# A change to a kernel

A Trainium2 kernel in raw Bass for eight cores. Each change is traced through the code before it is run; then its result is given, and at the end why.

## The inputs

From the reference program:

~~~python
D_MODEL = 1024
BATCH = 4
SEQ = 4096
DEPTH = 1
MEM_LEN = 256
D_MIX = D_MODEL
D_DIFF = D_MIX // 2
D_HGRN = D_MIX // 4
D_XMEM = D_MIX // 4
H_DIFF = 4
DH_DIFF = D_DIFF // (2 * H_DIFF)
H_HGRN = 4
DK_HGRN = D_HGRN // H_HGRN
H_XMEM = 4
DH_XMEM = D_XMEM // H_XMEM
D_IN_PROJ = 3 * D_DIFF + 5 * D_HGRN + D_XMEM
Q_BLOCK = 128
HGRN_CHUNK = 16
N_EXPERTS = 32
TOP_K = 4
D_EXPERT = D_MODEL
SWIGLU_ALPHA = 1.702
SWIGLU_LIMIT = 7.0
MOE_BLOCK = 256
NORM_EPS = 1e-5
def setup_inputs(seed: int = 0) -> dict:
    key = jax.random.key(seed)
    ks = jax.random.split(key, 24)
    nrm = lambda k, shape, sc: jax.random.normal(k, shape, jnp.float32) * sc
    beta = (8.0 * DEPTH) ** -0.25
    L = DEPTH
    return {
        "x": nrm(ks[0], (BATCH, SEQ, D_MODEL), 1.0),
        "mem": nrm(ks[1], (BATCH, MEM_LEN, D_MODEL), 1.0),
        "w_in": nrm(ks[2], (L, D_MODEL, D_IN_PROJ), D_MODEL ** -0.5),
        "lam_q1": nrm(ks[3], (L, DH_DIFF), 0.1),
        "lam_k1": nrm(ks[4], (L, DH_DIFF), 0.1),
        "lam_q2": nrm(ks[5], (L, DH_DIFF), 0.1),
        "lam_k2": nrm(ks[6], (L, DH_DIFF), 0.1),
        "diff_norm_w": 1.0 + nrm(ks[7], (L, 2 * DH_DIFF), 0.01),
        "hgrn_lb_fwd": nrm(ks[8], (L + 1, D_HGRN), 1.0),
        "hgrn_lb_bwd": nrm(ks[9], (L + 1, D_HGRN), 1.0),
        "hgrn_norm_w": 1.0 + nrm(ks[10], (L, D_HGRN), 0.01),
        "w_mem_kv": nrm(ks[11], (L, D_MODEL, 2 * D_XMEM), D_MODEL ** -0.5),
        "w_o": nrm(ks[12], (L, D_MIX, D_MODEL), D_MIX ** -0.5 * beta),
        "ln1_g": 1.0 + nrm(ks[13], (L, D_MODEL), 0.01),
        "ln1_b": nrm(ks[14], (L, D_MODEL), 0.01),
        "router_w": nrm(ks[15], (L, D_MODEL, N_EXPERTS), D_MODEL ** -0.5),
        "router_b": nrm(ks[16], (L, N_EXPERTS), 0.01),
        "w_gate_up": nrm(ks[17], (L, N_EXPERTS, D_MODEL, 2 * D_EXPERT), D_MODEL ** -0.5),
        "b_gate_up": nrm(ks[18], (L, N_EXPERTS, 2 * D_EXPERT), 0.01),
        "w_down": nrm(ks[19], (L, N_EXPERTS, D_EXPERT, D_MODEL), D_EXPERT ** -0.5 * beta),
        "b_down": nrm(ks[20], (L, N_EXPERTS, D_MODEL), 0.01),
        "ln2_g": 1.0 + nrm(ks[21], (L, D_MODEL), 0.01),
        "ln2_b": nrm(ks[22], (L, D_MODEL), 0.01),
    }
~~~

## The kernel

This version passes the check below. Parts that the changes do not touch are left out, as marked.

~~~python
import numpy as np
import concourse.bass as bass
import concourse.mybir as mybir
from concourse.bass_utils import run_bass_kernel_spmd
F32 = mybir.dt.float32
BF16 = mybir.dt.bfloat16
I32 = mybir.dt.int32
ALU = mybir.AluOpType
AF = mybir.ActivationFunctionType
AX = mybir.AxisListType
NCORES = 8
CAP = 384
NEXP = 32
# ... lines 14 to 18 left out
class Sig:
# ... lines 20 to 22 left out
        self.known = table.setdefault(name, {})
        self.final = bool(self.known)
    def up(self, key, by=1):
        self.n += by
        self.known[key] = self.n
        return self.sem, by
    def of(self, key):
        return self.sem, (self.known[key] if self.final else 1)
class Mem:
    def __init__(self, nc, base=16512, limit=229376 - 256):
        self.nc, self.at, self.limit, self.n = nc, base, limit, 0
    def new(self, name, shape, dtype):
        self.at = (self.at + 63) // 64 * 64
        size = int(np.prod(shape[1:])) * SIZE[dtype]
        assert self.at + size <= self.limit, f"SBUF overflow at {name}: {self.at + size}"
        self.n += 1
        t = self.nc.alloc_sbuf_tensor_at(f"{name}_{self.n}", list(shape), dtype, offset=self.at)
        self.at += size
        return t.ap()
def bc(ap, axis, shape):
    return ap.unsqueeze(axis).broadcast_to(list(shape))
class K:
    pass
def declare(nc):
    k = K()
    def din(name, shape, dt=F32):
        return nc.dram_tensor(name, list(shape), dt, kind="ExternalInput").ap()
# ... lines 50 to 64 left out
    k.w_gu = din("w_gu", [NEXP, 1024, 2048])
    k.b_gu = din("b_gu", [128, NEXP * 16])
    k.w_dn = din("w_dn", [NEXP, 1024, 1024])
    k.b_dn = din("b_dn", [NEXP, 1024])
    k.cst = din("cst", [128, 1024])
    k.augk_d = din("augk", [4, 8192])
# ... lines 71 to 78 stand in the diff
    return k
def stage_hgrn(nc, k, A, T):
    B0, B1, B2, B3, B4, B5, B6, B7 = k.B
    B2b = B2.bitcast(BF16)
    cst_f = k.cst_f
    MA, MB = cst_f[:, 0:128], cst_f[:, 128:256]
    ident_b = k.cst_b[:, 512:640]
# ... lines 86 to 94 left out
    gate = A.new("gate", [128, 2, 2048], BF16)
# ... lines 96 to 103 left out
    at = [A.new(f"at{i}", [128, 2, 32], F32) for i in range(2)]
# ... lines 105 to 114 left out
    def sig(name):
        return Sig(nc, "h_" + name, T)
# ... lines 117 to 120 left out
    vz, vg, vkt, vv, vq, vs, vA, vo, vfin = (sig(n) for n in ("vz", "vg", "vkt", "vv", "vq", "vs", "vA", "vo", "vfin"))
# ... lines 122 to 135 left out
    def left(n):
        s, kind, hp, _ = proj[n]
# ... lines 138 to 142 left out
    with nc.Block() as block:
        @block.sync
        def _(sp):
            sp.dma_start(out=k.cst_f, in_=k.cst).then_inc(*d_cst.up(0, 16))
            sp.dma_start(out=lb.rearrange("p r h -> p (r h)"), in_=k.lbp).then_inc(*d_lb.up(0, 16))
            sp.dma_start(out=hnw_t, in_=k.hnw).then_inc(*d_hnw.up(0, 16))
        @block.gpsimd
        def _(pool):
# ... lines 151 to 156 left out
            pool.dma_start(out=k.cst_b, in_=k.cst).then_inc(*d_cstb.up(0, 16))
# ... lines 158 to 168 left out
        def _(pe):
            def project(s, kinds):
                t = steps[s][0]
                xb = xTb[t % 2]
                for n, (ps, kind, hp, col) in enumerate(proj):
                    if ps != s or kind not in kinds:
                        continue
                    bk = (B0, B1)[n % 2]
# ... lines 177 to 187 left out
                    else:
# ... lines 189 to 191 left out
                        i.then_inc(*pp.up((s, kind, hp)))
# ... lines 193 to 224 left out
            def scores(s, half):
# ... lines 226 to 243 left out
                i.then_inc(*pA.up((s, half)))
# ... lines 245 to 289 left out
            pe.wait_ge(*vz.of("o1"))
            for r in range(8):
# ... lines 292 to 294 left out
                pe.matmul((B0, B1)[r % 2], lhsT=ones2, rhs=fin_sq[r % 2], start=True, stop=True).then_inc(*pn.up(r))
        @block.scalar
        def _(act):
            act.wait_ge(*vz.of("sub"))
            act.activation(out=lb[:, 0:4:2, :], in_=lb[:, 0:4:2, :], func=AF.Exp).then_inc(*ag.up("lb"))
            def out_copy(s, hp):
# ... lines 301 to 304 left out
                act.activation(out=oacc[:, hp, t0:t0 + 512], in_=B3, func=AF.Copy).then_inc(*ao.up((s, hp)))
            def decays(s, hp):
# ... lines 307 to 309 left out
                else:
                    act.wait_ge(*vz.of("ab"))
# ... lines 312 to 314 left out
                act.activation(out=Ab[:, :, 1:33], in_=bc(a, 1, [128, 64, 32]), func=AF.Copy).then_inc(*aab.up((s, hp)))
            def chunk_copy(s, hp):
# ... lines 317 to 319 left out
                for r in range(4):
                    c0 = 1 + 8 * r if fwd(s) else 25 - 8 * r
                    act.activation(out=Ub[hp][:, :, c0:c0 + 8], in_=(B4, B5, B6, B7)[r].rearrange("p (d n) -> p d n", n=8),
                                   func=AF.Copy).then_inc(*au.up((s, hp, r)))
            def states_out(s, hp):
# ... lines 325 to 329 left out
                act.activation(out=flat(Sb[hp]), in_=flat(Sc[hp]), func=AF.Copy).then_inc(*asb.up((s, hp)))
            def gate_a(s):
                t = steps[s][0]
                if s:
                    act.wait_ge(*vg.of((s - 1, "kk")))
                    if own(s - 1) and fwd(s - 1):
                        act.wait_ge(*aq.of((s - 1, "gate")))
                        act.wait_ge(*vq.of((s - 1, "q")))
                if fwd(s):
                    for hp in range(2):
                        act.wait_ge(*pp.of((s, "f", hp)))
                        act.activation(out=X[:, hp, :], in_=bank_of(s, "f", hp), func=AF.Exp).then_inc(*ag.up((s, "e", hp)))
                else:
                    if s == 8:
                        act.wait_ge(*vq.of((7, "b", 1)))
                    act.activation(out=X, in_=st_hfB[:, :, (t - 4) * 512:(t - 3) * 512], func=AF.Exp).then_inc(*ag.up((s, "e", 1)))
                act.wait_ge(*ag.of((s, "e", 1)))
                act.activation(out=X, in_=X, func=AF.Ln, bias=1.0).then_inc(*ag.up((s, "l")))
                act.wait_ge(*ag.of((s, "l")))
                act.activation(out=X, in_=X, func=AF.Exp, scale=-1.0).then_inc(*ag.up((s, "s")))
# ... lines 350 to 616 left out
def stage_kv(nc, k, A, T):
    B0, B1, B2, B3, B4, B5, B6, B7 = k.B
# ... lines 619 to 635 left out
    def sig(name):
        return Sig(nc, "k_" + name, T)
# ... lines 638 to 646 left out
    with nc.Block() as block:
# ... lines 648 to 668 left out
        def _(sp):
            sp.dma_start(out=lamraw, in_=k.lamv.unsqueeze(0).broadcast_to([128, 4, 64])).then_inc(*d_lam.up(0, 16))
            sp.dma_start(out=dnw_t, in_=k.dnw.broadcast_to([128, 128])).then_inc(*d_dnw.up(0, 16))
        @block.tensor
        def _(pe):
            pe.wait_ge(*k.d_wA.of(7))
            for tt in range(8):
                xb = xTa[tt % 2]
                pe.wait_ge(*d_x[tt % 2].of(tt))
                for g, (gt, kind, idx, col) in enumerate(groups):
                    if gt != tt:
                        continue
                    bk = fm_banks[g % 4]
# ... lines 682 to 686 left out
                for j in range(4):
                    t = tt * 4 + j
                    bk = tm_banks[t % 4]
# ... lines 690 to 709 left out
        def _(act):
            act.wait_ge(*vl.of("r1"))
            act.activation(out=lam_t[:, 1:3], in_=lam_t[:, 1:3], func=AF.Exp).then_inc(*al.up(0))
            for g, (tt, kind, idx, col) in enumerate(groups):
# ... lines 714 to 721 left out
                act.activation(out=out, in_=fm_banks[g % 4], func=AF.Copy).then_inc(*afm.up(g))
            for cc in range(2):
                act.wait_ge(*pm.of(("k", cc)))
                act.activation(out=k.mkT[:, cc, :], in_=fm_banks[(NG + cc) % 4][:, 0:256], func=AF.Copy).then_inc(*am.up(("k", cc)))
        @block.vector
        def _(v):
            v.wait_ge(*d_lam.of(0))
            v.tensor_tensor(out=lamtmp[:, 0, :], in0=lamraw[:, 0, :], in1=lamraw[:, 1, :], op=ALU.mult).then_inc(*vl.up("m0"))
            v.tensor_tensor(out=lamtmp[:, 1, :], in0=lamraw[:, 2, :], in1=lamraw[:, 3, :], op=ALU.mult).then_inc(*vl.up("m1"))
            v.wait_ge(*vl.of("m1"))
            v.reduce_sum(out=lam_t[:, 1:2], in_=lamtmp[:, 0, :], axis=AX.X).then_inc(*vl.up("r0"))
            v.reduce_sum(out=lam_t[:, 2:3], in_=lamtmp[:, 1, :], axis=AX.X).then_inc(*vl.up("r1"))
            v.memset(k.Vx[:, :, :, 128:129], 1.0).then_inc(*vc.up("vx"))
            v.memset(k.mvx[:, :, :, 64:65], 1.0).then_inc(*vc.up("mvx"))
            for h in range(4):
                v.tensor_scalar(out=k.eye8[:, h, :], in0=k.cst_b[:, 512:640], scalar1=8.0 * SLOPES[h], scalar2=None,
                                op0=ALU.mult).then_inc(*vc.up(("eye", h)))
# ... lines 739 to 745 left out
            v.tensor_scalar(out=lam_t[:, 0:1], in0=lam_t[:, 0:1], scalar1=-0.2, scalar2=None, op0=ALU.add).then_inc(*vl.up("lam"))
            v.wait_ge(*d_dnw.of(0))
            v.tensor_scalar(out=dnw_t, in0=dnw_t, scalar1=0.8, scalar2=None, op0=ALU.mult).then_inc(*vl.up("dnw"))
            for mb in range(2):
                v.wait_ge(*pm.of(("v", mb)))
                v.tensor_copy(out=k.mvx[:, mb, :, 0:64], in_=tm_banks[mb][:, 0:256].rearrange("p (h d) -> p h d", h=4),
                              ).then_inc(*vc.up(("mv", mb)))
def stage_attention(nc, k, A, T):
    P = k.P
    Vx, lam_t, dnw_t, oT = k.Vx, k.lam_t, k.dnw_t, k.oT
    A.at = k.wmark
    Pt = [A.new(f"Pt{i}", [128, 2, 2, 256], BF16) for i in range(4)]
    of = [A.new(f"of{i}", [128, 2, 4, 128], F32) for i in range(2)]
# ... lines 759 to 765 left out
    def sig(name):
        return Sig(nc, "a_" + name, T)
    ps, pv, pt, ar, vz, vo, vsq, vc = (sig(n) for n in ("ps", "pv", "pt", "ar", "vz", "vo", "vsq", "vc"))
# ... lines 769 to 785 left out
    with nc.Block() as block:
        @block.tensor
        def _(pe):
            def scores(n):
# ... lines 790 to 800 left out
                else:
                    q0 = 2048 + q * 256
                    for x, kb in enumerate(what):
                        ks, k0 = slice(kb * 128, (kb + 1) * 128), kb * 128
                        cs = slice(x * 256, (x + 1) * 256)
# ... lines 806 to 820 left out
            def outputs(n):
                g, q, h, what, first, last = slots[n]
                Og = O[g % 2]
                if first and g >= 2:
                    pe.wait_ge(*vo.of(g - 2))
# ... lines 826 to 846 left out
        def _(act):
            def norm(q):
                r = ss[q % 2]
                act.wait_ge(*vsq.of((q, 3)))
                act.activation(out=r, in_=r, func=AF.Ln, bias=k.eps_t, scale=1.0 / 128).then_inc(*ar.up((q, 0)))
                act.wait_ge(*ar.of((q, 0)))
                act.activation(out=r, in_=r, func=AF.Exp, scale=-0.5).then_inc(*ar.up((q, 1)))
            for n in range(N):
# ... lines 855 to 859 left out
                act.activation(out=Pt[n % 4][:, :, 0:w, :], in_=S[n % 2].rearrange("p (m x t) -> p m x t", m=2, x=2)[:, :, 0:w, :],
                               func=AF.Exp, scale=0.125).then_inc(*pt.up(n))
# ... lines 862 to 865 left out
        def _(v):
# ... lines 867 to 873 left out
            for n in range(N):
# ... lines 875 to 878 left out
                if g >= 2:
                    v.wait_ge(*vo.of(g - 2))
                v.wait_ge(*pv.of(n))
                if h == "m":
                    for j in range(2):
                        v.reciprocal(out=r[:, j, :], in_=Og[j][:, 64:260:65]).then_inc(*vz.up((g, j)))
                    v.wait_ge(*vz.of((g, 1)))
# ... lines 886 to 889 left out
                    i.then_inc(*vo.up(g))
# ... lines 891 to 893 left out
                for j in range(2):
                    v.reciprocal(out=r[:, j, 0:2], in_=Og[j][:, 128:258:129]).then_inc(*vz.up((g, j)))
                v.wait_ge(*vz.of((g, 1)))
                v.tensor_scalar(out=r[:, :, 1:2], in0=r[:, :, 1:2], scalar1=lam_t[:, 0:1], scalar2=None, op0=ALU.mult,
                                ).then_inc(*vz.up((g, "lam")))
                v.wait_ge(*vz.of((g, "lam")))
                if g:
                    v.wait_ge(*vo.of(g - 1))
                for j in range(2):
                    v.tensor_scalar(out=tt_[:, j, :], in0=Og[j][:, 129:257], scalar1=r[:, j, 1:2], scalar2=None, op0=ALU.mult,
                                    ).then_inc(*vz.up((g, "t", j)))
                if q >= 2:
                    v.wait_ge(*vc.of((q - 2, 1, 3)))
                for j in range(2):
                    v.wait_ge(*vz.of((g, "t", j)))
                    i = v.scalar_tensor_tensor(out=of[q % 2][:, j, h, :], in0=Og[j][:, 0:128], scalar=r[:, j, 0:1],
                                               in1=tt_[:, j, :], op0=ALU.mult, op1=ALU.add)
                i.then_inc(*vo.up(g))
                v.wait_ge(*vo.of(g))
# ... lines 913 to 915 left out
                v.tensor_tensor(out=scr, in0=o, in1=o, op=ALU.mult).then_inc(*vz.up((g, "sq")))
                v.wait_ge(*vz.of((g, "sq")))
                v.reduce_sum(out=ss[q % 2][:, :, h], in_=scr, axis=AX.X).then_inc(*vsq.up((q, h)))
            results(7)
def layer_norm_dve(v, act_rs, own, key, t, bst, mv, g, b):
    v.bn_stats(out=bst[:, 0, :], in_=t[:, 0:512]).then_inc(*own.up((key, "s0")))
    v.bn_stats(out=bst[:, 1, :], in_=t[:, 512:1024]).then_inc(*own.up((key, "s1")))
    v.wait_ge(*own.of((key, "s1")))
    v.bn_aggr(out=mv[:, 0:2], in_=bst).then_inc(*own.up((key, "mv")))
    v.wait_ge(*act_rs.of((key, 1)))
    v.tensor_scalar(out=t, in0=t, scalar1=mv[:, 0:1], scalar2=mv[:, 2:3], op0=ALU.subtract, op1=ALU.mult,
                    ).then_inc(*own.up((key, "n")))
    v.wait_ge(*own.of((key, "n")))
    v.tensor_tensor(out=t, in0=t, in1=g, op=ALU.mult).then_inc(*own.up((key, "g")))
    v.wait_ge(*own.of((key, "g")))
    v.tensor_tensor(out=t, in0=t, in1=b, op=ALU.add).then_inc(*own.up((key, "ln")))
def layer_norm_act(act, act_rs, vector, key, mv, eps):
    act.wait_ge(*vector.of((key, "mv")))
    act.activation(out=mv[:, 2:3], in_=mv[:, 1:2], func=AF.Ln, bias=eps, scale=1.0).then_inc(*act_rs.up((key, 0)))
    act.wait_ge(*act_rs.of((key, 0)))
    act.activation(out=mv[:, 2:3], in_=mv[:, 2:3], func=AF.Exp, scale=-0.5).then_inc(*act_rs.up((key, 1)))
def stage_route(nc, k, A, T):
    B0, B1, B2, B3, B4, B5, B6, B7 = k.B
    ident_f, ident_b = k.cst_f[:, 512:640], k.cst_b[:, 512:640]
    B2b = B2.bitcast(BF16)
    ecap = k.cst_f[:, 904:936]
    tri_b, ones_b = k.cst_b[:, 640:768], k.cst_b[:, 776:904]
    wo = A.new("wo", [128, 8, 1024], BF16)
    catT = [A.new(f"catT{i}", [128, 6, 128], BF16) for i in range(2)]
    lnt = A.new("lnt", [128, 4, 1024], F32)
    rw = A.new("rw", [128, 8, 32], F32)
    rb = A.new("rb", [128, 32], F32)
# ... lines 948 to 954 stand in the diff
             "mv": A.new(f"mv{i}", [128, 4], F32), "mskb": A.new(f"mskb{i}", [128, 32], BF16)}
        for nm, w in (("lg", 32), ("v8", 8), ("negv0", 1), ("e4", 4), ("s4", 2), ("msk", 32), ("eg", 32),
# ... lines 957 to 966 stand in the diff
    po, ptr, plg, prk, pto = sig("po"), sig("ptr"), sig("plg"), sig("prk"), sig("pto")
    act_, arm, ahb, aht, aeg = sig("act"), sig("arm"), sig("ahb"), sig("aht"), sig("aeg")
    v_, zp = sig("v"), sig("zp")
    with nc.Block() as block:
        @block.gpsimd
        def _(pool):
            for c in range(8):
                pool.dma_start(out=wo[:, c, :], in_=k.w_o[c * 128:(c + 1) * 128, :]).then_inc(*d_w.up(c, 16))
            pool.memset(zpad, 0.0).then_inc(*zp.up(0))
            bound = pool.to_reg(NEXP * CAP - 1)
            pool.wait_ge(*d_z.of(NEXP - 1))
            for ti in range(16):
                pool.wait_ge(*ahb.of(ti))
                for j in range(4):
                    pool.wait_ge(*v_.of((ti, "slot", j)))
                    pool.indirect_dma_start(
                        out=k.Xs, out_offset=bass.IndirectOffsetOnAxis(ap=k.tokslot[:, ti * 4 + j:ti * 4 + j + 1], axis=0),
                        in_=hb[ti % 2], in_offset=None, bounds_check=bound, oob_is_err=False,
                    ).then_inc(*d_sc[ti % 2][j].up(ti, 16))
            for i in range(2):
                for j in range(4):
                    pool.wait_ge(*d_sc[i][j].of(14 + i))
        @block.sync
        def _(sp):
            sp.dma_start(out=lnt, in_=k.lnp.unsqueeze(0).broadcast_to([128, 4, 1024])).then_inc(*d_c.up("ln", 16))
# ... lines 992 to 997 stand in the diff
            for ti in range(17):
                if ti < 16:
                    if ti >= 2:
                        sp.wait_ge(*v_.of((ti - 2, "z", 1)))
                    sp.dma_start(out=xt[ti % 2], in_=k.x_own[ti * 128:(ti + 1) * 128, :]).then_inc(*d_x[ti % 2].up(ti, 16))
                if ti:
                    sp.wait_ge(*v_.of((ti - 1, "ln")))
                    sp.dma_start(out=k.Hf[(ti - 1) * 128:ti * 128, :], in_=zt[(ti - 1) % 2],
# ... lines 1006 to 1011 stand in the diff
                if ti:
                    pe.wait_ge(*act_.of(ti - 1))
                for c in range(6):
                    i = pe.transpose(out=B2b[:, c * 128:(c + 1) * 128], in_=k.oT[:, ti, c * 128:(c + 1) * 128], identity=ident_b)
                i.then_inc(*pto.up(ti))
            pe.wait_ge(*d_c.of("rb"))
            turn(0)
            pe.wait_ge(*d_w.of(7))
            for ti in range(16):
                t0 = ti * 128
                pe.wait_ge(*act_.of(ti))
                for half in range(2):
                    bk = (B0, B1)[half]
                    cs = slice(half * 512, (half + 1) * 512)
                    if ti:
                        pe.wait_ge(*v_.of((ti - 1, "z", half)))
                    for c in range(8):
                        lhsT = k.ohg[:, c - 4, t0:t0 + 128] if c in (4, 5) else catT[ti % 2][:, c if c < 4 else c - 2, :]
                        i = pe.matmul(bk, lhsT=lhsT, rhs=wo[:, c, cs], start=(c == 0), stop=(c == 7))
                    i.then_inc(*po.up((ti, half)))
# ... lines 1032 to 1035 left out
                pe.wait_ge(*v_.of((ti, "ln")))
                for c in range(8):
                    i = pe.transpose(out=(B4 if c < 4 else B5)[:, (c % 4) * 128:(c % 4 + 1) * 128],
                                     in_=zt[ti % 2][:, c * 128:(c + 1) * 128], identity=ident_f)
# ... lines 1040 to 1043 left out
                for c in range(8):
                    i = pe.matmul(B6[:, 0:32], lhsT=P[ti % 2]["hT"][:, c, :], rhs=rw[:, c, :], start=(c == 0), stop=(c == 7))
# ... lines 1046 to 1049 left out
                pe.matmul(B7[:, 0:32], lhsT=tri_b, rhs=P[ti % 2]["mskb"], start=True, stop=True)
                pe.matmul(B7[:, 32:64], lhsT=ones_b, rhs=P[ti % 2]["mskb"], start=True, stop=True).then_inc(*prk.up(ti))
        @block.scalar
        def _(act):
            for ti in range(16):
                p, z, hT = P[ti % 2], zt[ti % 2], P[ti % 2]["hT"]
                if ti >= 2:
                    act.wait_ge(*po.of((ti - 2, 1)))
                act.wait_ge(*pto.of(ti))
                act.activation(out=catT[ti % 2].rearrange("p c t -> p (c t)"), in_=B2b[:, 0:768], func=AF.Copy,
                               ).then_inc(*act_.up(ti))
                layer_norm_act(act, arm, v_, ti, p["mv"], k.eps_t)
                if ti >= 2:
# ... lines 1063 to 1069 stand in the diff
                act.activation(out=hT[:, 0:4, :].rearrange("p c t -> p (c t)"), in_=B4, func=AF.Copy).then_inc(*aht.up((ti, 0)))
                act.activation(out=hT[:, 4:8, :].rearrange("p c t -> p (c t)"), in_=B5, func=AF.Copy).then_inc(*aht.up((ti, 1)))
                act.wait_ge(*v_.of((ti, "negv0")))
                act.activation(out=p["e4"], in_=p["v8"][:, 0:4], func=AF.Exp, bias=p["negv0"]).then_inc(*aeg.up((ti, 0)))
                act.activation(out=p["eg"], in_=p["lg"], func=AF.Exp, bias=p["negv0"]).then_inc(*aeg.up((ti, 1)))
        @block.vector
        def _(v):
            v.memset(carry, 0.0).then_inc(*v_.up((-1, "carry")))
            v.wait_ge(*d_c.of("rb"))
            for ti in range(16):
                p, x, z = P[ti % 2], xt[ti % 2], zt[ti % 2]
                lg, v8, negv0, e4, s4, msk, mskb, eg, rnk, slm, ovf, oh, slf = (
                    p[n] for n in ("lg", "v8", "negv0", "e4", "s4", "msk", "mskb", "eg", "rnk", "slm", "ovf", "oh", "slf"))
                v.wait_ge(*d_x[ti % 2].of(ti))
                if ti >= 2:
                    v.wait_ge(*d_hf[ti % 2].of(ti - 2))
                    v.wait_ge(*ptr.of(ti - 2))
                    v.wait_ge(*ahb.of(ti - 2))
                for half in range(2):
                    bk = (B0, B1)[half]
                    cs = slice(half * 512, (half + 1) * 512)
                    v.wait_ge(*po.of((ti, half)))
                    v.scalar_tensor_tensor(out=z[:, cs], in0=x[:, cs], scalar=ALPHA, in1=bk, op0=ALU.mult, op1=ALU.add,
                                           ).then_inc(*v_.up((ti, "z", half)))
                v.wait_ge(*v_.of((ti, "z", 1)))
                layer_norm_dve(v, arm, v_, ti, z, p["bst"], p["mv"], lnt[:, 0, :], lnt[:, 1, :])
                v.wait_ge(*plg.of(ti))
                v.tensor_tensor(out=lg, in0=B6[:, 0:32], in1=rb, op=ALU.add).then_inc(*v_.up((ti, "lg")))
                v.wait_ge(*v_.of((ti, "lg")))
                v.max(out=v8, in_=lg).then_inc(*v_.up((ti, "v8")))
                v.wait_ge(*v_.of((ti, "v8")))
                v.tensor_scalar(out=negv0, in0=v8[:, 0:1], scalar1=-1.0, scalar2=None, op0=ALU.mult).then_inc(*v_.up((ti, "negv0")))
                v.wait_ge(*aeg.of((ti, 0)))
                v.reduce_sum(out=s4[:, 0:1], in_=e4, axis=AX.X).then_inc(*v_.up((ti, "s4")))
# ... lines 1104 to 1115 stand in the diff
                v.wait_ge(*prk.of(ti))
                v.wait_ge(*v_.of((ti - 1, "carry")))
                v.tensor_tensor(out=rnk, in0=B7[:, 0:32], in1=carry, op=ALU.add).then_inc(*v_.up((ti, "rnk")))
                v.wait_ge(*v_.of((ti, "rnk")))
                v.tensor_tensor(out=carry, in0=B7[:, 32:64], in1=carry, op=ALU.add).then_inc(*v_.up((ti, "carry")))
                v.tensor_tensor(out=slm, in0=rnk, in1=ecap, op=ALU.add).then_inc(*v_.up((ti, "slm")))
                v.tensor_scalar(out=ovf, in0=rnk, scalar1=float(CAP), scalar2=1.0e6, op0=ALU.is_gt, op1=ALU.mult).then_inc(*v_.up((ti, "ovf")))
                v.wait_ge(*v_.of((ti, "ovf")))
                v.tensor_tensor(out=slm, in0=slm, in1=ovf, op=ALU.add).then_inc(*v_.up((ti, "slm2")))
                for j in range(4):
                    v.wait_ge(*v_.of((ti, "slf", j - 1) if j else (ti, "slm2")))
                    v.tensor_scalar(out=oh, in0=lg, scalar1=v8[:, j:j + 1], scalar2=None, op0=ALU.is_equal).then_inc(*v_.up((ti, "oh", j)))
                    v.wait_ge(*v_.of((ti, "oh", j)))
                    v.tensor_tensor(out=oh, in0=oh, in1=slm, op=ALU.mult).then_inc(*v_.up((ti, "ohs", j)))
# ... lines 1130 to 1143 stand in the diff
    actT = A.new("actT", [128, 8, CAP], BF16)
    gt = [A.new(f"gt{i}", [128, CAP], F32) for i in range(2)]
# ... lines 1146 to 1152 stand in the diff
        return Sig(nc, "m_" + name, T)
    d_ln, d_b = sig("d_ln"), sig("d_b")
    d_g = [[sig(f"d_g{i}{j}") for j in range(2)] for i in range(2)]
    d_d = [sig("d_d0"), sig("d_d1")]
    d_xs = [sig("d_xs0"), sig("d_xs1")]
    d_y = [sig("d_y0"), sig("d_y1")]
    ptx, pg, pl, pdn = sig("ptx"), sig("pg"), sig("pl"), sig("pdn")
    axt, asg, ay = sig("axt"), sig("asg"), sig("ay")
    vxt, vg, vl, vt, vact = sig("vxt"), sig("vg"), sig("vl"), sig("vt"), sig("vact")
    with nc.Block() as block:
        @block.gpsimd
        def _(pool):
            for e in range(NEXP):
# ... lines 1166 to 1172 left out
                for c in range(8):
                    pool.dma_start(out=wdn[e % 2][:, c, :], in_=k.w_dn[e, c * 128:(c + 1) * 128, :],
                                   ).then_inc(*d_d[e % 2].up((e, c), 16))
        @block.sync
        def _(sp):
            sp.dma_start(out=k.lnt2, in_=k.lnp.unsqueeze(0).broadcast_to([128, 4, 1024])).then_inc(*d_ln.up(0, 16))
# ... lines 1179 to 1185 stand in the diff
            for e in range(NEXP):
                if e + 1 < NEXP:
                    load(e + 1)
                for r in range(3):
                    n = e * 3 + r
                    sp.wait_ge(*ay.of((n, 1)))
                    sp.dma_start(out=k.Ys[n * 128:(n + 1) * 128, :], in_=yb[n % 2]).then_inc(*d_y[n % 2].up(n, 16))
            sp.wait_ge(*d_y[0].of(94))
            sp.wait_ge(*d_y[1].of(95))
        @block.tensor
        def _(pe):
            def turn(e):
                pe.wait_ge(*d_xs[e % 2].of(e))
                for r in range(3):
# ... lines 1200 to 1204 left out
                    for c in range(8):
                        i = pe.transpose(out=tb[:, c * 128:(c + 1) * 128], in_=xs[e % 2][:, r, c * 128:(c + 1) * 128],
                                         identity=ident_b)
                    i.then_inc(*ptx.up((e, r)))
            turn(0)
            for e in range(NEXP):
# ... lines 1211 to 1234 left out
                for r in range(3):
                    n = e * 3 + r
                    for half in range(2):
                        By = B5 if half == 0 else B6
                        if n:
                            pe.wait_ge(*ay.of((n - 1, half)))
                        for fc in range(8):
                            i = pe.matmul(By, lhsT=actT[:, fc, r * 128:(r + 1) * 128],
                                          rhs=wd[:, fc, half * 512:(half + 1) * 512], start=(fc == 0), stop=(fc == 7))
                        i.then_inc(*pdn.up((e, r, half)))
        @block.scalar
        def _(act):
            def turn(e, r):
                act.wait_ge(*ptx.of((e, r)))
                if e >= 2 and r == 0:
                    act.wait_ge(*pl.of((e - 2, 7)))
                act.activation(out=xsT[e % 2][:, :, r * 128:(r + 1) * 128], in_=B3b.rearrange("p (c t) -> p c t", c=8),
                               func=AF.Copy).then_inc(*axt.up((e, r)))
            turn(0, 0)
            turn(0, 2)
            for e in range(NEXP):
                for fc in range(8):
# ... lines 1257 to 1260 left out
                    act.activation(out=sg[fc % 2], in_=gt[fc % 2], func=AF.Sigmoid, scale=1.702).then_inc(*asg.up(n))
                if e + 1 < NEXP:
                    turn(e + 1, 0)
                    turn(e + 1, 2)
                for r in range(3):
                    n = e * 3 + r
                    if n >= 2:
# ... lines 1268 to 1275 stand in the diff
                v.wait_ge(*ptx.of((e, 1)))
                if e >= 2:
                    v.wait_ge(*pl.of((e - 2, 7)))
                v.tensor_copy(out=xsT[e % 2][:, :, 128:256], in_=B7b.rearrange("p (c t) -> p c t", c=8)).then_inc(*vxt.up(e))
            v.wait_ge(*d_b.of(0))
            turn(0)
            for e in range(NEXP):
                if e:
                    v.wait_ge(*pdn.of((e - 1, 2, 1)))
                for fc in range(8):
                    n = e * 8 + fc
                    Bg, Bl = (B0, B1) if fc % 2 == 0 else (B2, B4)
# ... lines 1288 to 1291 left out
                    v.tensor_scalar(out=g, in0=Bg[:, 0:CAP], scalar1=bgu[:, e, 0, fc:fc + 1], scalar2=7.0, op0=ALU.add,
                                    op1=ALU.min).then_inc(*vg.up(n))
                    v.wait_ge(*pl.of((e, fc)))
                    v.tensor_scalar(out=l, in0=Bl[:, 0:CAP], scalar1=bgu[:, e, 1, fc:fc + 1], scalar2=7.0, op0=ALU.add,
                                    op1=ALU.min).then_inc(*vl.up(n))
                    v.wait_ge(*vl.of(n))
                    v.tensor_scalar(out=l, in0=l, scalar1=-7.0, scalar2=1.0, op0=ALU.max, op1=ALU.add).then_inc(*vt.up((n, 0)))
                    v.wait_ge(*vt.of((n, 0)))
                    v.tensor_tensor(out=l, in0=l, in1=g, op=ALU.mult).then_inc(*vt.up((n, 1)))
                    v.wait_ge(*vt.of((n, 1)))
                    v.wait_ge(*asg.of(n))
                    v.tensor_tensor(out=actT[:, fc, :], in0=l, in1=s, op=ALU.mult).then_inc(*vact.up((e, fc)))
# ... lines 1304 to 1391 stand in the diff
        A = Mem(nc)
        k.cst_f = A.new("cst_f", [128, 1024], F32)
# ... lines 1394 to 1400 stand in the diff
        k.wmark = A.at
        k.wA = A.new("wA", [128, 8, 1792], BF16)
        k.xTa = [A.new("xTa0", [128, 8, 512], BF16)]
        omark = A.at
        k.xTa.append(A.new("xTa1", [128, 8, 512], BF16))
        k.wmem = A.new("wmem", [128, 8, 512], BF16)
        k.memTb = A.new("memTb", [128, 8, 256], BF16)
        A.at = omark
        k.oT = A.new("oT", [128, 16, 768], BF16)
        k.a4mark = A.at
        k.d_wA = Sig(nc, "d_wA", T)
        k.d_xa = [Sig(nc, "d_xa0", T), Sig(nc, "d_xa1", T)]
        A.at = k.wmark
        stage_hgrn(nc, k, A, T)
        A.at = k.a4mark
        stage_kv(nc, k, A, T)
        stage_attention(nc, k, A, T)
        A.at = k.a4mark
# ... lines 1419 to 1424 stand in the diff
    emit(bass.Bass("TRN2", target_bir_lowering=False), table)
    nc = bass.Bass("TRN2", target_bir_lowering=False)
    emit(nc, table)
    return nc
def make_consts():
    c = np.zeros((128, 1024), np.float32)
# ... lines 1431 to 1441 left out
    c[:, 904:936] = (np.arange(NEXP) * CAP - 1)[None, :]
    return c
def make_alibi_tabs():
# ... lines 1445 to 1447 left out
    augk = np.stack([rows, -rows], axis=1).reshape(4, 8192)
    augq = np.stack([np.stack([np.full(2048, 8 * m), np.full(2048, 8 * m), -8 * m * 16 * (t // 16), -8 * m * (t % 16)])
                     for m in SLOPES], axis=1).astype(np.float32).reshape(4, 8192)
    i, j = np.arange(256)[None, None, :], np.arange(128)[:, None, None] + 128 * np.arange(2)[None, :, None]
    return augk, augq, -np.abs(i - j).astype(np.float32).reshape(128, 512)
def prep_inputs(inp):
# ... lines 1454 to 1483 left out
    for c in range(NCORES):
        b, hf = c // 2, c % 2
# ... lines 1486 to 1501 left out
def kernel(**inputs):
# ... lines 1503 to 1508 left out
    for c in range(NCORES):
        b, hf = c // 2, c % 2
# ... lines 1511 to 1516 left out
~~~

## The check

Each version is built for the chip and then run in the instruction-level simulator with its race detector on. The run must end, and the outputs must be finite and agree with the reference within bounds. A version can fail by a data race, a semaphore race, a deadlock, NaN or inf, wrong values, a read of memory that it has not written, or a refusal by the build. The simulator fills memory that was never written with NaN and refuses most reads of bytes that still belong to an earlier tile.

## Change 1, to the kernel above

~~~diff
--- before.py
+++ after.py
@@ -71,8 +71,8 @@
     k.augq_d = din("augq", [4, 8192])
     k.ddiag_d = din("ddiag", [128, 512])
     k.out = nc.dram_tensor("out", [2048, 1024], F32, kind="ExternalOutput").ap()
-    k.Xs = nc.dram_tensor("Xs", [NEXP * CAP, 1024], BF16, kind="Internal").ap()
-    k.Ys = nc.dram_tensor("Ys", [NEXP * CAP, 1024], BF16, kind="Internal").ap()
+    k.Xs = nc.dram_tensor("Xs", [NEXP * CAP, 1088], BF16, kind="Internal").ap()
+    k.Ys = nc.dram_tensor("Ys", [NEXP * CAP + 128, 1024], BF16, kind="Internal").ap()
     k.Hf = nc.dram_tensor("Hf", [2048, 1024], F32, kind="Internal").ap()
     k.P = nc.alloc_psum_tensor("psum", [128, 4096], F32).ap()
     k.B = [k.P[:, i * 512:(i + 1) * 512] for i in range(8)]
@@ -948,7 +948,7 @@
     carry = A.new("carry", [128, 32], F32)
     xt = [A.new(f"xt{i}", [128, 1024], F32) for i in range(2)]
     zt = [A.new(f"zt{i}", [128, 1024], F32) for i in range(2)]
-    hb = [A.new(f"hb{i}", [128, 1024], BF16) for i in range(2)]
+    hb = [A.new(f"hb{i}", [128, 1088], BF16) for i in range(2)]
     P = []
     for i in range(2):
         d = {"hT": A.new(f"hT{i}", [128, 8, 128], F32), "bst": A.new(f"bst{i}", [128, 2, 6], F32),
@@ -957,10 +957,10 @@
                       ("rnk", 32), ("slm", 32), ("ovf", 32), ("oh", 32), ("slf", 4)):
             d[nm] = A.new(f"{nm}{i}", [128, w], F32)
         P.append(d)
-    zpad = A.new("zpad", [128, 3, 1024], BF16)
+    zpad = A.new("zpad", [128, 3, 1088], BF16)
     def sig(name):
         return Sig(nc, "r_" + name, T)
-    d_w, d_h, d_c, d_z = sig("d_w"), sig("d_h"), sig("d_c"), sig("d_z")
+    d_w, d_c, d_z, d_zy = sig("d_w"), sig("d_c"), sig("d_z"), sig("d_zy")
     d_x = [sig("d_x0"), sig("d_x1")]
     d_hf = [sig("d_hf0"), sig("d_hf1")]
     d_sc = [[sig(f"d_sc{i}{j}") for j in range(4)] for i in range(2)]
@@ -992,6 +992,7 @@
             sp.dma_start(out=rw, in_=k.router_w.rearrange("(c p) e -> p c e", p=128)).then_inc(*d_c.up("rw", 16))
             sp.dma_start(out=rb, in_=k.router_b.broadcast_to([128, 32])).then_inc(*d_c.up("rb", 16))
             sp.wait_ge(*zp.of(0))
+            sp.dma_start(out=k.Ys[NEXP * CAP:NEXP * CAP + 128, :], in_=zpad[:, 0, 0:1024]).then_inc(*d_zy.up(0, 16))
             for e in range(NEXP):
                 sp.dma_start(out=k.Xs[e * CAP:(e + 1) * CAP, :].rearrange("(r p) d -> p r d", p=128), in_=zpad,
                              ).then_inc(*d_z.up(e, 16))
@@ -1006,6 +1007,7 @@
                                  ).then_inc(*d_hf[(ti - 1) % 2].up(ti - 1, 16))
             for i in range(2):
                 sp.wait_ge(*d_hf[i].of(14 + i))
+            sp.wait_ge(*d_zy.of(0))
         @block.tensor
         def _(pe):
             def turn(ti):
@@ -1063,7 +1065,7 @@
                     for j in range(4):
                         act.wait_ge(*d_sc[ti % 2][j].of(ti - 2))
                 act.wait_ge(*v_.of((ti, "ln")))
-                act.activation(out=hb[ti % 2], in_=z, func=AF.Copy).then_inc(*ahb.up(ti))
+                act.activation(out=hb[ti % 2][:, 0:1024], in_=z, func=AF.Copy).then_inc(*ahb.up(ti))
                 act.wait_ge(*ptr.of(ti))
                 if ti >= 2:
                     act.wait_ge(*plg.of(ti - 2))
@@ -1104,12 +1106,14 @@
                 v.wait_ge(*v_.of((ti, "s4")))
                 v.reciprocal(out=s4[:, 1:2], in_=s4[:, 0:1]).then_inc(*v_.up((ti, "r4")))
                 v.wait_ge(*v_.of((ti, "r4")))
-                v.tensor_scalar(out=k.tokgate[:, ti, :], in0=e4, scalar1=s4[:, 1:2], scalar2=None, op0=ALU.mult).then_inc(*v_.up((ti, "gate")))
                 v.tensor_scalar(out=msk, in0=lg, scalar1=v8[:, 3:4], scalar2=None, op0=ALU.is_ge).then_inc(*v_.up((ti, "msk")))
                 v.wait_ge(*aeg.of((ti, 1)))
                 v.wait_ge(*v_.of((ti, "msk")))
                 v.scalar_tensor_tensor(out=k.tokG[:, ti, :], in0=eg, scalar=s4[:, 1:2], in1=msk, op0=ALU.mult, op1=ALU.mult,
                                        ).then_inc(*v_.up((ti, "G")))
+                v.wait_ge(*ahb.of(ti))
+                v.wait_ge(*v_.of((ti, "G")))
+                v.tensor_copy(out=hb[ti % 2][:, 1024:1088].bitcast(F32), in_=k.tokG[:, ti, :]).then_inc(*v_.up((ti, "Gb")))
                 if ti >= 2:
                     v.wait_ge(*prk.of(ti - 2))
                 v.tensor_copy(out=mskb, in_=msk).then_inc(*v_.up((ti, "mskb")))
@@ -1130,14 +1134,15 @@
                     v.wait_ge(*v_.of((ti, "ohs", j)))
                     v.reduce_sum(out=slf[:, j:j + 1], in_=oh, axis=AX.X).then_inc(*v_.up((ti, "slf", j)))
                 v.wait_ge(*v_.of((ti, "slf", 3)))
+                v.tensor_scalar(out=k.getslot[:, ti * 4:ti * 4 + 4], in0=slf, scalar1=float(NEXP * CAP), scalar2=None,
+                                op0=ALU.min).then_inc(*v_.up((ti, "get")))
                 for j in range(4):
                     v.tensor_copy(out=k.tokslot[:, ti * 4 + j:ti * 4 + j + 1], in_=slf[:, j:j + 1]).then_inc(*v_.up((ti, "slot", j)))
 def stage_experts(nc, k, A, T):
     B0, B1, B2, B3, B4, B5, B6, B7 = k.B
     ident_b = k.cst_b[:, 512:640]
     k.lnt2 = A.new("lnt2", [128, 4, 1024], F32)
-    k.bst2 = A.new("bst2", [128, 2, 6], F32)
-    k.mv2 = A.new("mv2", [128, 4], F32)
+    k.cmark = A.at
     wgu = [A.new(f"wgu{i}", [128, 8, 2048], BF16) for i in range(2)]
     wdn = [A.new(f"wdn{i}", [128, 8, 1024], BF16) for i in range(2)]
     bgu = A.new("bgu", [128, NEXP, 2, 8], F32)
@@ -1146,7 +1151,7 @@
     lt = [A.new(f"lt{i}", [128, CAP], F32) for i in range(2)]
     sg = [A.new(f"sg{i}", [128, CAP], F32) for i in range(2)]
     yb = [A.new(f"yb{i}", [128, 1024], BF16) for i in range(2)]
-    xs = [A.new(f"xs{i}", [128, 3, 1024], BF16) for i in range(2)]
+    xs = [A.new(f"xs{i}", [128, 3, 1088], BF16) for i in range(2)]
     xsT = [A.new(f"xsT{i}", [128, 8, CAP], BF16) for i in range(2)]
     B3b, B7b = B3.bitcast(BF16), B7.bitcast(BF16)
     def sig(name):
@@ -1179,7 +1184,7 @@
             sp.dma_start(out=bgu.rearrange("p e j c -> p (e j c)"), in_=k.b_gu).then_inc(*d_b.up(0, 16))
             def load(e):
                 if e >= 2:
-                    sp.wait_ge(*ptx.of((e - 2, 2)))
+                    sp.wait_ge(*ay.of((e * 3 - 4, 1)))
                 sp.dma_start(out=xs[e % 2], in_=k.Xs[e * CAP:(e + 1) * CAP, :].rearrange("(r p) d -> p r d", p=128),
                              ).then_inc(*d_xs[e % 2].up(e, 16))
             load(0)
@@ -1268,8 +1273,9 @@
                         act.wait_ge(*d_y[n % 2].of(n - 2))
                     for half in range(2):
                         act.wait_ge(*pdn.of((e, r, half)))
+                        gate = xs[e % 2][:, r, 1024 + 2 * e:1026 + 2 * e].bitcast(F32)
                         act.activation(out=yb[n % 2][:, half * 512:(half + 1) * 512], in_=B5 if half == 0 else B6,
-                                       func=AF.Copy).then_inc(*ay.up((n, half)))
+                                       func=AF.Copy, scale=gate).then_inc(*ay.up((n, half)))
         @block.vector
         def _(v):
             def turn(e):
@@ -1304,88 +1310,116 @@
                 if e + 1 < NEXP:
                     turn(e + 1)
 def stage_combine(nc, k, A, T):
-    B0, B1, B2, B3, B4 = k.B[:5]
-    ident_f = k.cst_f[:, 512:640]
-    yk = [A.new(f"yk{i}", [128, 4, 1024], BF16) for i in range(2)]
-    hf = [A.new(f"hf{i}", [128, 1024], F32) for i in range(2)]
+    B0, B1, B2, B3, B4, B5, B6, B7 = k.B
+    ident_f, ident_b = k.cst_f[:, 512:640], k.cst_b[:, 512:640]
+    NY, NH = 4, 4
+    yk = [A.new(f"yk{i}", [128, 4, 1024], BF16) for i in range(NY)]
+    hf = [A.new(f"hf{i}", [128, 1024], F32) for i in range(NH)]
+    zt = [A.new(f"zn{i}", [128, 1024], F32) for i in range(2)]
+    bst = [A.new(f"bst{i}", [128, 2, 6], F32) for i in range(2)]
+    mv = [A.new(f"mv{i}", [128, 4], F32) for i in range(2)]
     bdn_t = A.new("bdn_t", [32, 1024], F32)
-    GT = A.new("GT", [32, 128], F32)
+    GT = A.new("GT", [32, 16, 128], F32)
+    g2, b2 = k.lnt2[:, 2, :], k.lnt2[:, 3, :]
     def sig(name):
         return Sig(nc, "c_" + name, T)
     d_b = sig("d_b")
-    d_h = [sig("d_h0"), sig("d_h1")]
-    d_k = [[sig(f"d_k{i}{j}") for j in range(4)] for i in range(2)]
-    d_o = [sig("d_o0"), sig("d_o1")]
-    ptg, pb, az, agt, ars, v_ = sig("ptg"), sig("pb"), sig("az"), sig("agt"), sig("ars"), sig("v")
+    d_h = [sig(f"d_h{i}") for i in range(NH)]
+    d_k = [[sig(f"d_k{i}{j}") for j in range(4)] for i in range(NY)]
+    d_o = [sig(f"d_o{i}") for i in range(NH)]
+    ptg, pb, agt, ars, az, vz, vm, vo = (sig(n) for n in ("ptg", "pb", "agt", "ars", "az", "vz", "vm", "vo"))
     with nc.Block() as block:
         @block.sync
         def _(sp):
             sp.dma_start(out=bdn_t, in_=k.b_dn).then_inc(*d_b.up(0, 16))
-            for ti in range(17):
+            for ti in range(18):
                 if ti < 16:
-                    if ti >= 2:
-                        sp.wait_ge(*d_o[ti % 2].of(ti - 2))
-                    sp.dma_start(out=hf[ti % 2], in_=k.Hf[ti * 128:(ti + 1) * 128, :]).then_inc(*d_h[ti % 2].up(ti, 16))
-                if ti:
-                    sp.wait_ge(*v_.of((ti - 1, "ln")))
-                    sp.dma_start(out=k.out[(ti - 1) * 128:ti * 128, :], in_=hf[(ti - 1) % 2],
-                                 ).then_inc(*d_o[(ti - 1) % 2].up(ti - 1, 16))
-            sp.wait_ge(*d_o[0].of(14))
-            sp.wait_ge(*d_o[1].of(15))
+                    if ti >= NH:
+                        sp.wait_ge(*d_o[ti % NH].of(ti - NH))
+                    sp.dma_start(out=hf[ti % NH], in_=k.Hf[ti * 128:(ti + 1) * 128, :]).then_inc(*d_h[ti % NH].up(ti, 16))
+                if ti >= 2:
+                    sp.wait_ge(*vo.of((ti - 2, "b")))
+                    sp.dma_start(out=k.out[(ti - 2) * 128:(ti - 1) * 128, :], in_=hf[(ti - 2) % NH],
+                                 ).then_inc(*d_o[(ti - 2) % NH].up(ti - 2, 16))
+            for ti in range(12, 16):
+                sp.wait_ge(*d_o[ti % NH].of(ti))
         @block.gpsimd
         def _(pool):
-            bound = pool.to_reg(NEXP * CAP - 1)
+            bound = pool.to_reg(NEXP * CAP)
             for ti in range(16):
-                pool.wait_ge(*az.of(ti))
+                if ti >= NY:
+                    pool.wait_ge(*pb.of((ti - NY, 1)))
                 for j in range(4):
                     pool.indirect_dma_start(
-                        out=yk[ti % 2][:, j, :], out_offset=None, in_=k.Ys,
-                        in_offset=bass.IndirectOffsetOnAxis(ap=k.tokslot[:, ti * 4 + j:ti * 4 + j + 1], axis=0),
-                        bounds_check=bound, oob_is_err=False).then_inc(*d_k[ti % 2][j].up(ti, 16))
+                        out=yk[ti % NY][:, j, :], out_offset=None, in_=k.Ys,
+                        in_offset=bass.IndirectOffsetOnAxis(ap=k.getslot[:, ti * 4 + j:ti * 4 + j + 1], axis=0),
+                        bounds_check=bound, oob_is_err=False).then_inc(*d_k[ti % NY][j].up(ti, 16))
         @block.tensor
         def _(pe):
+            for ti in range(16):
+                i = pe.transpose(out=(B4, B5, B6, B7)[ti // 4][0:32, ti % 4 * 128:(ti % 4 + 1) * 128], in_=k.tokG[:, ti, :],
+                                 identity=ident_f)
+                if ti % 4 == 3:
+                    i.then_inc(*ptg.up(ti // 4))
             pe.wait_ge(*d_b.of(0))
             for ti in range(16):
-                if ti:
-                    pe.wait_ge(*agt.of(ti - 1))
-                pe.transpose(out=B4[0:32, 0:128], in_=k.tokG[:, ti, :], identity=ident_f).then_inc(*ptg.up(ti))
-                pe.wait_ge(*agt.of(ti))
+                pe.wait_ge(*agt.of(ti // 4))
                 for half in range(2):
-                    bk = (B0, B1)[half] if ti % 2 == 0 else (B2, B3)[half]
+                    bk, cs = (B0, B1, B2, B3)[ti % 2 * 2 + half], slice(half * 512, (half + 1) * 512)
                     if ti >= 2:
-                        pe.wait_ge(*v_.of((ti - 2, "h", half)))
-                    pe.matmul(bk, lhsT=GT, rhs=bdn_t[:, half * 512:(half + 1) * 512], start=True, stop=True,
-                              ).then_inc(*pb.up((ti, half)))
+                        pe.wait_ge(*vz.of((ti - 2, half)))
+                    pe.matmul(bk, lhsT=GT[:, ti, :], rhs=bdn_t[:, cs], start=True, stop=False)
+                    for j in range(4):
+                        if half == 0:
+                            pe.wait_ge(*d_k[ti % NY][j].of(ti))
+                        i = pe.matmul(bk, lhsT=ident_b, rhs=yk[ti % NY][:, j, cs], start=False, stop=(j == 3))
+                    i.then_inc(*pb.up((ti, half)))
         @block.scalar
         def _(act):
-            for ti in range(18):
-                if ti < 16:
-                    if ti >= 2:
-                        act.wait_ge(*v_.of((ti - 2, "k", 3)))
-                    act.memzero(yk[ti % 2]).then_inc(*az.up(ti))
-                    act.wait_ge(*ptg.of(ti))
-                    if ti:
-                        act.wait_ge(*pb.of((ti - 1, 1)))
-                    act.activation(out=GT, in_=B4[0:32, 0:128], func=AF.Copy).then_inc(*agt.up(ti))
-                    layer_norm_act(act, ars, v_, ti, k.mv2, k.eps_t)
+            for i in range(4):
+                act.wait_ge(*ptg.of(i))
+                act.activation(out=GT[:, i * 4:i * 4 + 4, :].rearrange("p i t -> p (i t)"), in_=(B4, B5, B6, B7)[i][0:32, :],
+                               func=AF.Copy).then_inc(*agt.up(i))
+            for ti in range(16):
+                m, h, z = mv[ti % 2], hf[ti % NH], zt[ti % 2]
+                act.wait_ge(*vm.of((ti, "mv")))
+                act.activation(out=m[:, 2:3], in_=m[:, 1:2], func=AF.Ln, bias=k.eps_t).then_inc(*ars.up((ti, 0)))
+                act.wait_ge(*ars.of((ti, 0)))
+                act.activation(out=m[:, 2:3], in_=m[:, 2:3], func=AF.Exp, scale=-0.5).then_inc(*ars.up((ti, 1)))
+                if ti >= 2:
+                    act.wait_ge(*vo.of((ti - 2, "g")))
+                act.wait_ge(*vm.of((ti, "shift")))
+                act.activation(out=z, in_=h, func=AF.Identity, bias=m[:, 3:4], scale=m[:, 2:3]).then_inc(*az.up(ti))
         @block.vector
         def _(v):
+            def scale(ti):
+                h, z = hf[ti % NH], zt[ti % 2]
+                v.wait_ge(*az.of(ti))
+                v.tensor_tensor(out=z, in0=z, in1=g2, op=ALU.mult).then_inc(*vo.up((ti, "m")))
+                v.wait_ge(*vo.of((ti, "m")))
+                v.tensor_tensor(out=h, in0=z, in1=b2, op=ALU.add).then_inc(*vo.up((ti, "b")))
+                vo.known[(ti, "g")] = vo.n
             for ti in range(16):
-                h, y = hf[ti % 2], yk[ti % 2]
-                v.wait_ge(*d_h[ti % 2].of(ti))
+                h, m, b = hf[ti % NH], mv[ti % 2], bst[ti % 2]
+                v.wait_ge(*d_h[ti % NH].of(ti))
+                if ti >= 2:
+                    v.wait_ge(*az.of(ti - 2))
                 for half in range(2):
-                    bk = (B0, B1)[half] if ti % 2 == 0 else (B2, B3)[half]
-                    cs = slice(half * 512, (half + 1) * 512)
+                    bk, cs = (B0, B1, B2, B3)[ti % 2 * 2 + half], slice(half * 512, (half + 1) * 512)
                     v.wait_ge(*pb.of((ti, half)))
                     v.scalar_tensor_tensor(out=h[:, cs], in0=h[:, cs], scalar=ALPHA, in1=bk, op0=ALU.mult, op1=ALU.add,
-                                           ).then_inc(*v_.up((ti, "h", half)))
-                for j in range(4):
-                    v.wait_ge(*d_k[ti % 2][j].of(ti))
-                    v.wait_ge(*(v_.of((ti, "k", j - 1)) if j else v_.of((ti, "h", 1))))
-                    v.scalar_tensor_tensor(out=h, in0=y[:, j, :], scalar=k.tokgate[:, ti, j:j + 1], in1=h, op0=ALU.mult,
-                                           op1=ALU.add).then_inc(*v_.up((ti, "k", j)))
-                v.wait_ge(*v_.of((ti, "k", 3)))
-                layer_norm_dve(v, ars, v_, ti, h, k.bst2, k.mv2, k.lnt2[:, 2, :], k.lnt2[:, 3, :])
+                                           ).then_inc(*vz.up((ti, half)))
+                for half in range(2):
+                    v.wait_ge(*vz.of((ti, half)))
+                    v.bn_stats(out=b[:, half, :], in_=h[:, half * 512:(half + 1) * 512]).then_inc(*vm.up((ti, half)))
+                v.wait_ge(*vm.of((ti, 1)))
+                v.bn_aggr(out=m[:, 0:2], in_=b).then_inc(*vm.up((ti, "mv")))
+                if ti:
+                    scale(ti - 1)
+                v.wait_ge(*ars.of((ti, 1)))
+                v.scalar_tensor_tensor(out=m[:, 3:4], in0=m[:, 0:1], scalar=-1.0, in1=m[:, 2:3], op0=ALU.mult, op1=ALU.mult,
+                                       ).then_inc(*vm.up((ti, "shift")))
+            scale(15)
 def emit(nc, T):
     k = declare(nc)
     with nc.allow_low_precision(reason="bf16 matmul operands, fp32 accumulation"):
@@ -1394,7 +1428,7 @@
         k.cst_b = A.new("cst_b", [128, 1024], BF16)
         k.eps_t = A.new("small", [128, 64], F32)[:, 0:1]
         k.tokslot = A.new("tokslot", [128, 64], I32)
-        k.tokgate = A.new("tokgate", [128, 16, 4], F32)
+        k.getslot = A.new("getslot", [128, 64], I32)
         k.tokG = A.new("tokG", [128, 16, 32], F32)
         pM = A.at
         k.ohg = A.new("ohg", [128, 2, 2048], BF16)
@@ -1419,6 +1453,7 @@
         stage_route(nc, k, A, T)
         A.at = pM
         stage_experts(nc, k, A, T)
+        A.at = k.cmark
         stage_combine(nc, k, A, T)
 def build_program():
     table = {}
~~~

### Trace

1. The diff, hunk by hunk.
- `declare`: Xs rows widen to 1088 bf16, and Ys gains 128 rows.
- `stage_route` buffers: `hb` and `zpad` widen to 1088. `d_h` goes and `d_zy` comes.
- Route SP: one DMA from `zpad` into Ys rows 12288..12415, waited for at the end.
- Route Scalar: the copy into `hb` is limited to columns 0:1024.
- Route Vector: `tokgate` goes, `tokG` is copied into `hb[:, 1024:1088]` as fp32, and `getslot` is computed.
- `stage_experts`: `bst2` and `mv2` go, `cmark` comes, `xs` widens, `load` waits on `ay`, and the output copy takes `scale=gate`.
- `stage_combine`: rewritten with 4 `yk`, 4 `hf`, 2 `zt`, banks B0-B3 for sums and B4-B7 for transposes.
- `emit`: `tokgate` becomes `getslot`, and `A.at = k.cmark` precedes the combine.

2. Widths first. 32 fp32 gates take 64 bf16 columns, and 1024 + 64 = 1088. The pad DMA (`zpad`, [128,3,1088]), the scatter (`hb`, [128,1088]) and the load (`xs`, [128,3,1088]) all match Xs rows of 1088. The Ys pad DMA moves `zpad[:, 0, 0:1024]` into 128 rows of 1024. These close.

3. Who writes `hb[:, 1024:1088]` before the scatter reads it? The copy signals `"Gb"` on `v_`, and the scatter waits on `v_.of((ti, "slot", j))`, a later count on the same semaphore. Vector is strict FIFO by the Trainium skill's PSUM page, so the copy has been counted by then.

4. Does the copy at ti = 2 overwrite bytes that scatter 0 still reads? Vector runs `v.wait_ge(*ahb.of(ti))`, and Scalar waits on `d_sc[ti % 2][j].of(ti - 2)` for all four j before that activation. Ordered. Could the new wait deadlock? Scalar's `ahb(ti)` needs `v_(ti, "ln")`, already issued, and scatters of ti-2, whose slots were issued two trips earlier. It also precedes `aeg(ti,1)`, which Vector has already waited for. No cycle.
The copy reads `tokG` behind `v.wait_ge(*v_.of((ti, "G")))`. The bitcast begins at byte 2048 of a row of 2176 bytes, so alignment holds.

5. Removed `gate` in route: its key has no printed reader after the change, and `tokgate` has none either. `d_h` has none in the printed route lines; its few omitted PE lines cannot be checked. The `"r4"` wait stays before `"G"` reads `s4[:, 1:2]`.

6. `getslot`: a normal slot is e*384 - 1 + rank, at most 12287. An overflowing rank adds 1.0e6, and the min gives 12288, an exact integer for the int32 output. Row 12288 is the first zero row of Ys, and the combine's bound is `pool.to_reg(NEXP * CAP)` = 12288, so every index is inside. Hence every `yk` row is written and the old `memzero` is no longer needed.
The zero row is sent after `zp.of(0)` and `d_zy` is waited for by SP before its block ends.

7. Experts: `gate = xs[e % 2][:, r, 1024 + 2e : 1026 + 2e]` seen as fp32 is [128,1] at byte 2176r + 2048 + 4e, a multiple of 4. e = 31 ends at column 1088. An ACTIVATE takes a [128,1] pointer scale by the Trainium skill's ScalarE page. The value is `tokG` column e, the masked normalised exponential, which is the old gate of that expert. Empty slots hold 0 from `zpad`, so their rows become finite zeros.

8. Is `xs` present and stable when Scalar reads the gate? Scalar's `turn` waits on `ptx(e, r)`, behind PE's `d_xs` wait. The reload `load(e)` waits on `ay.of((e * 3 - 4, 1))`: for e = 2 that is n = 2, expert 0's last row block; for e = 31 it is n = 89, expert 29's last. All gate reads precede it. Deadlock? `load(e + 1)` at SP trip e needs n = 3e - 1, which SP already waited for at the end of trip e-1. No new blocking.

9. Space in experts: pM = 16512 + 4096 + 2048 + 256 + 256 + 256 + 2048 = 25472; `lnt2` ends at 41856 = `cmark`; the rest reaches about 187008, limit 229120. Combine adds 32768 + 16384 + 8192 + 256 + 4096 + 8192 to 41856, about 111744. Route's growth is small. `lnt2` lies below `cmark`, so the overlay does not cover it. The overlaid bytes: `yb` stores are awaited at d_y 94 and 95, and the weights and `xs` have been consumed before that.
No wait on `d_ln` is printed; the reads of `lnt2` stay on Vector in the same stage, so that dependence itself is not changed by the diff.

10. Combine, PE. Sixteen fp32 transposes [128,32] to [32,128] fill four per bank in B4-B7. Each overwrites its own columns, so a bit clear between them is harmless. `ptg` fires after the fourth, Scalar copies [32,512] into `GT`, and PE waits on `agt.of(ti // 4)`. Scalar reads B4 while PE may write B5: different banks.
Accumulation: the GT matmul has start=True, four identity matmuls have start=False, all into one 512-column bank with one open group. Operands pair fp32 with fp32 and bf16 with bf16. Does K = 32 followed by K = 128 cross row tiles? Both begin at row 0, and MATMULs complete in program order by the Trainium skill's TensorE page. The result is G·b_dn plus the four gated rows, as before.

11. Bank and buffer reuse. At ti = 2, PE rewrites B0 after `vz(0, 0)` and B1 after `vz(0, 1)`. Pool at ti = 4 refills `yk[0]` after `pb(0, 1)`, which follows all PE reads of it. Each `d_k` semaphore has one DMA in flight, since PE waited for `d_k(0)` before `pb(0)`.

12. `hf` ring. SP trip 0 loads 0, trip 1 loads 1, trip 2 loads 2 and then waits for `vo(0, "b")`. That comes from `scale(0)` in Vector trip 1, which needs `hf[1]`, already requested. Trip 4 waits for `d_o(0)`, issued at trip 2. Trip 17 stores tile 15 after `scale(15)`. The tail waits for 12..15. No cycle.

13. Scalar against Vector. Trip ti: Vector issues `"mv"`, then `scale(ti-1)` waits for `az(ti-1)`, which needs `shift(ti-1)` from the previous trip and `vo(ti-3, "g")` from `scale(ti-3)` in trip ti-2. Scalar then reaches `vm(ti, "mv")` and signals `ars(ti, 1)`, and Vector computes `shift(ti)`. At ti = 15 the same holds. `"g"` is set to `vo.n` just after `"b"`, so it means that z has been read.
Does Vector overwrite `mv` or `bst` early at ti = 2? It waits for `az(0)` first. Scalar's read of `h` waits on `shift`, which follows both `vz` waits.

14. Arithmetic: `m[:, 3]` = -mean·rstd, z = rstd·h + m3, then times g2 plus b2. This is the old normalisation. `h` is overwritten by `"b"` only after `az`, and the store waits for `"b"`.
Same-engine reads of fresh Vector results have waits: `vz` before bn_stats, `vm(ti, 1)` before bn_aggr, `"m"` before the add.

15. Weighing. No fault survived. The riskiest new access is Scalar's read of `gate` from `xs`, and `sp.wait_ge(*ay.of((e * 3 - 4, 1)))` closes it against the reload. Residual risk lies in builder acceptance of the mixed-dtype accumulation and in the omitted lines. The forecast is a pass.

Verdict before the run: it passes the check (chance of passing: 86 in 100).

### Result

The version produced NaN or inf.

~~~text
NonfiniteError: hb0_85_14202 has 2 nan elements, 0.0014361213235294116%
~~~

## Trying a fix

`hb0` holds 128 x 1088 = 139264 bf16 elements, and 2 of them are the printed 0.001436 percent. `v.tensor_copy(out=hb[ti % 2][:, 1024:1088].bitcast(F32), ...)`, added by the change, stores each fp32 gate across two bf16 columns. The low column is mantissa bits. Where its eight exponent bits are all ones and its fraction is not zero, it is a bf16 NaN. About 512 nonzero gates per tile at a chance near 1 in 256 give about two. The scatter then reads all of `hb` as bf16; `Xs` and the load into `xs` carry the same words. A repair can store finite bf16 numbers: a rounded gate and a residual, 32 columns each, summed in fp32 before `scale=gate`. This keeps the row width and nearly the gate's precision.

~~~diff
--- before.py
+++ after.py
@@ -1114,5 +1114,8 @@
                 v.wait_ge(*ahb.of(ti))
                 v.wait_ge(*v_.of((ti, "G")))
-                v.tensor_copy(out=hb[ti % 2][:, 1024:1088].bitcast(F32), in_=k.tokG[:, ti, :]).then_inc(*v_.up((ti, "Gb")))
+                v.tensor_copy(out=hb[ti % 2][:, 1024:1056], in_=k.tokG[:, ti, :]).then_inc(*v_.up((ti, "Gb")))
+                v.wait_ge(*v_.of((ti, "Gb")))
+                v.tensor_tensor(out=hb[ti % 2][:, 1056:1088], in0=k.tokG[:, ti, :], in1=hb[ti % 2][:, 1024:1056],
+                                op=ALU.subtract).then_inc(*v_.up((ti, "Gl")))
                 if ti >= 2:
                     v.wait_ge(*prk.of(ti - 2))
@@ -1152,4 +1155,5 @@
     sg = [A.new(f"sg{i}", [128, CAP], F32) for i in range(2)]
     yb = [A.new(f"yb{i}", [128, 1024], BF16) for i in range(2)]
+    gsc = A.new("gsc", [128, NEXP, 3], F32)
     xs = [A.new(f"xs{i}", [128, 3, 1088], BF16) for i in range(2)]
     xsT = [A.new(f"xsT{i}", [128, 8, CAP], BF16) for i in range(2)]
@@ -1274,5 +1278,6 @@
                     for half in range(2):
                         act.wait_ge(*pdn.of((e, r, half)))
-                        gate = xs[e % 2][:, r, 1024 + 2 * e:1026 + 2 * e].bitcast(F32)
+                        act.wait_ge(*vxt.of(("g", e)))
+                        gate = gsc[:, e, r:r + 1]
                         act.activation(out=yb[n % 2][:, half * 512:(half + 1) * 512], in_=B5 if half == 0 else B6,
                                        func=AF.Copy, scale=gate).then_inc(*ay.up((n, half)))
@@ -1284,4 +1289,6 @@
                     v.wait_ge(*pl.of((e - 2, 7)))
                 v.tensor_copy(out=xsT[e % 2][:, :, 128:256], in_=B7b.rearrange("p (c t) -> p c t", c=8)).then_inc(*vxt.up(e))
+                v.tensor_tensor(out=gsc[:, e, :], in0=xs[e % 2][:, :, 1024 + e], in1=xs[e % 2][:, :, 1056 + e],
+                                op=ALU.add).then_inc(*vxt.up(("g", e)))
             v.wait_ge(*d_b.of(0))
             turn(0)
~~~

Every bf16 column of `hb`, `Xs` and `xs` now holds a finite number. The residual waits for `"Gb"`, and the slot counts that release the scatter come later. `gsc` has a column per expert, so nothing is rewritten, and costs 384 bytes. Scalar waits for the sum before it signals `ay`, so the reload of `xs` follows Vector's read. The remaining risks are the mixed-dtype subtraction and a later fault in the combine that the NaN hid. Chance of passing: 84 in 100.

The patched version passed the check.

The run confirms that with both gate parts stored as bf16 numbers the check passes; no chip run was made. The patch only quiets the check: a chip's copy would have passed the fp32 bits on unchanged. It gives up the exact fp32 gate, keeping a rounded value and a rounded residual, and adds one Vector instruction per tile and one per expert. The forecast's "a column per expert" is loose: `[128, NEXP, 3]` gives each expert three. No run tested a hunk alone.

## Why change 1 failed

A plain DMA that casts nothing passes bits on, and this check judges them as numbers of the dtype under which they are read. That rule is inferred from the message, whose percentage counts all the bf16 elements of `hb0`, and from the code. For a bf16-to-bf16 DMA on a chip the bits have no such meaning: nothing is cast, and the Trainium skill's DMA page calls a plain copy a memcpy.

Before the change, `hb` held only converted activations, written by `act.activation(out=hb[ti % 2], in_=z, func=AF.Copy)`, and the gates stayed in the fp32 tile `tokgate`.

On a chip. Only the checker objects to this; by the code and the pages no harm to the result on a chip follows (not run).

The trace in hindsight. The widths in step 2 are right, but the step closed `hb`, `zpad` and `xs` on them and never asked under which dtype the gate bytes are read. Step 3 asked who writes `hb[:, 1024:1088]` and in what order, and step 4 checked the bitcast for alignment only. It was assumed that bytes written as fp32 may be read as bf16 by a copy. The printed code shows the mismatch: `bitcast(F32)` on the write, bare `in_=hb[ti % 2]` on the scatter.

Step 7 looked only at the final `.bitcast(F32)` read, which is sound, and not at the DMAs between. Step 15 therefore named Scalar's read of `gate` from `xs` as the riskiest access, rather than the typed reads on the way, and wrongly found that no fault survived.

The deciding points of steps 4, 8 and 11 on order hold: the patched version keeps those waits and passes.

To carry over. When a change stores the bits of one dtype in a tile of another, check the dtype of every access that reads them, DMAs included. Under this finite check they can read as NaN or inf though the bytes are right, as the low half of an fp32 number can in bf16.
